# A change to a kernel

A Trainium2 kernel in raw Bass. Each change is traced through the code before it is run; then its result is given, and at the end why.

## The inputs

From the reference program:

~~~python
D_MODEL = 1024
BATCH = 1
SEQ = 512
DEPTH = 2
GRID_W = 64
CTX_LEN = 256
N_EVEN = (DEPTH + 1) // 2
N_ODD = DEPTH // 2
EPS = 1e-6
NA_HEADS = 8
NA_HEAD_DIM = 64
D_A = NA_HEADS * NA_HEAD_DIM
NA_WIN_H_MAX = 8
NA_WIN_W = 16
D_B = 512
CONV_WIDTH = 31
D_IN_AB = 3 * D_A + 2 * D_B
ML_HEADS = 8
ML_QK_DIM = 64
ML_V_DIM = 128
D_CQK = ML_HEADS * ML_QK_DIM
D_CV = ML_HEADS * ML_V_DIM
ML_SHORT_CONV = 5
ML_CHUNK = 128
D_IN_C = 2 * D_CQK + 2 * D_CV + 4 * ML_HEADS
ROPE_BASE = 10000.0
D_FF = ((math.ceil(8 * D_MODEL / 3) + 255) // 256) * 256
kernel_name = 'hybrid_na_conformer_mlstm_dit_block'
_drawn_inputs = setup_inputs
def setup_inputs(seed: int = 0) -> dict:
    key = jax.random.key(seed)
    ks = iter(jax.random.split(key, 40))
    nrm = lambda shape, s: jax.random.normal(next(ks), shape, jnp.float32) * s
    D = D_MODEL
    inp = {}
    inp['x'] = nrm((BATCH, SEQ, D), 1.0)
    inp['c'] = nrm((BATCH, D), 1.0)
    inp['ctx'] = nrm((BATCH, CTX_LEN, D), 1.0)
    inp['c_ctx'] = nrm((D,), 1.0)
    inp['ada_w'] = nrm((DEPTH, D, 6 * D), 0.5 * D ** -0.5)
    inp['ada_b'] = nrm((DEPTH, 6 * D), 0.02)
    inp['norm_mix_g'] = 1.0 + nrm((DEPTH, D), 0.02)
    inp['norm_ffn_g'] = 1.0 + nrm((DEPTH, D), 0.02)
    inp['ffn_w_gate'] = nrm((DEPTH, D, D_FF), D ** -0.5)
    inp['ffn_w_up'] = nrm((DEPTH, D, D_FF), D ** -0.5)
    inp['ffn_w_down'] = nrm((DEPTH, D_FF, D), D_FF ** -0.5)
    inp['ab_w_in'] = nrm((N_EVEN, D, D_IN_AB), D ** -0.5)
    inp['na_q_norm_g'] = 1.0 + nrm((N_EVEN, NA_HEAD_DIM), 0.02)
    inp['na_k_norm_g'] = 1.0 + nrm((N_EVEN, NA_HEAD_DIM), 0.02)
    inp['na_rpb'] = nrm((N_EVEN, NA_HEADS, 2 * NA_WIN_H_MAX - 1, 2 * NA_WIN_W - 1), 0.1)
    inp['conv_w'] = nrm((N_EVEN, CONV_WIDTH, D_B), CONV_WIDTH ** -0.5)
    inp['conv_b'] = nrm((N_EVEN, D_B), 0.02)
    inp['conv_ln_g'] = 1.0 + nrm((N_EVEN, D_B), 0.02)
    inp['conv_ln_b'] = nrm((N_EVEN, D_B), 0.02)
    inp['ab_w_out'] = nrm((N_EVEN, D_A + D_B, D), (D_A + D_B) ** -0.5)
    inp['ml_w_in'] = nrm((N_ODD, D, D_IN_C), D ** -0.5)
    inp['ml_conv_w'] = nrm((N_ODD, ML_SHORT_CONV, 2 * D_CQK), ML_SHORT_CONV ** -0.5)
    inp['ml_conv_b'] = nrm((N_ODD, 2 * D_CQK), 0.02)
    inp['ml_gate_b'] = jnp.concatenate([nrm((N_ODD, 2 * ML_HEADS), 0.1),
                                        3.0 + nrm((N_ODD, 2 * ML_HEADS), 0.5)], axis=-1)
    inp['ml_norm_g'] = 1.0 + nrm((N_ODD, D_CV), 0.02)
    inp['ml_w_out'] = nrm((N_ODD, D_CV, D), D_CV ** -0.5)
    return inp
def setup_inputs(seed=0):
    import zlib
    import numpy as np
    out = dict(_drawn_inputs(seed))
    spreads = {}
    factors = {'norm_mix_g': 8.0,
     'norm_ffn_g': 6.523,
     'na_q_norm_g': 8.0,
     'na_k_norm_g': 8.0,
     'na_rpb': 8.0,
     'conv_b': 8.0,
     'conv_ln_g': 24.254,
     'conv_ln_b': 25.829,
     'ml_conv_b': 64.0,
     'ml_norm_g': 64.0}
    for name, (base, spread) in spreads.items():
        noise = np.random.default_rng([zlib.crc32(name.encode()), seed]).standard_normal(out[name].shape)
        drawn = base * np.exp(spread * noise) if base else spread * noise
        out[name] = __import__('jax').numpy.asarray(drawn.astype(out[name].dtype))
    for name, factor in factors.items():
        out[name] = (out[name] * factor).astype(out[name].dtype)
    return out
~~~

## The kernel

This version passes the check below. Parts that the changes do not touch are left out, as marked.

~~~python
import concourse.bass as bass
from concourse import mybir
from contextlib import ExitStack
import numpy as np
D = 1024
KT = D // 128
LAT, CTX = 512, 256
T = LAT + CTX
F = 2816
FT = F // 128
GD_END = 24
GROUPS = ((0, 6), (6, 6), (12, 6), (18, 4))
# ... lines 13 to 18 left out
TAPS = 31
MTAPS = 5
EPS = 1e-6
BIG = 1e30
CH = LAT // 128
NC = T // 128
R_V = 0
R_AB = R_V + 4
R_O0 = R_AB + 16
R_F0 = R_O0 + 8
R_ML = R_F0 + 2 * PLAIN + 32
R_GATE = R_ML + 16
R_O1 = R_GATE + 8
R_F1 = R_O1 + 8
NP = R_F1 + 2 * FT + 32
NR = NP + 2 * (FT - PLAIN)
SM = {}
_at = 0
for _name, _n in (("ada_b", 96), ("mix_g", 16), ("ffn_g", 16), ("q_g", 1), ("k_g", 1), ("conv_w", 4 * TAPS),
                  ("conv_b", 4), ("ln_g", 4), ("ln_b", 4), ("mconv_w", 8 * MTAPS), ("mconv_b", 8),
                  ("mnorm_g", 8), ("c", 16)):
    SM[_name] = (_at, _at + _n)
    _at += _n
NSM = _at
CN = {}
_at = 0
for _name, _n in (("ident", 128), ("flip", 128), ("upto", 128), ("from", 128), ("pair", 128), ("ones", 128),
                  ("rot", 128), ("fold", 2), ("cos", LAT), ("sin", LAT)):
    CN[_name] = (_at, _at + _n)
    _at += _n
NCN = _at
LOG_EXP = "natural_log_exp_and_others"
KB_OFF = (0, 64, 192, 320, 448)
VSLOT = {1: 0, 2: 1, 3: 2, 5: 3, 6: 4, 0: 5, 4: 6}
VPIECES = ((1, 64, 128), (2, 192, 128), (3, 320, 128), (5, 512, 128), (6, 640, 128), (0, 0, 64), (4, 448, 64))
def key_blocks(t):
    out = [(5, 0, 128), (6, 128, 128)]
    if t < 4:
        n0 = 64 if t == 0 else 128
        n1 = 64 if t == 3 else 128
        out += sorted([(t, 256, n0), (t + 1, 256 + n0, n1)], key=lambda b: -b[2])
    return out
AB = tuple((x[0], int(x[1])) for x in "g0 u0 g1 u1 V0 q0 k0 g2 u2 V1 q1 k1 g3 u3 q2 k2 V2 q3 k3 V3".split())
AB_P = {x: p for p, x in enumerate(AB)}
AB_ROWS = tuple(R_V + hp if kind == "V" else R_AB + 4 * hp + "qkug".index(kind) for kind, hp in AB)
PRE = 10
NU = 24
# ... lines 66 to 71 stand in the diff
    return (PRE + s // 3, *SLOT_K[s % 3]) if s < 30 else None
def ended(s):
    return PRE + s // 3 if 0 <= s < 30 and s % 3 == 2 else None
def finished(U):
    return ended(2 * U), ended(2 * U - 1), ended(2 * U - 2), ended(2 * U - 3)
def kind_of(p):
    return AB[p] if p is not None else (None, None)
ORDER = ((4, 5, 0, 1, 2, 3), (5, 4, 3, 2, 1, 0))
STEP = ((2, 3, 4, 5), (5, 4, 3, 2))
NML = 24
WOVEN = 6
def gate_at(d, c):
    return (c + 2) % 6 if d == 0 else c
def unit_of(n):
    return n // 4, n % 4 // 2, n % 2
def unit_slots(n):
    if n < 12:
        i = WOVEN + n
        return ((i, 0, 4),), ((i, 4, 8),)
    return {12: (((18, 0, 6),), ((18, 6, 8), (19, 0, 4))), 13: (((19, 4, 8), (20, 0, 2)), ((20, 2, 8),)),
            14: (((21, 0, 6),), ((21, 6, 8), (22, 0, 4))), 15: (((22, 4, 8), (23, 0, 4)), ((23, 4, 8),))}[n]
def biased_count(U):
    return 8 * (U // 6) + 2 * min(U % 6 + 1, 4)
def program(nc, A, out):
    f32, f32r = mybir.dt.float32, mybir.dt.float32r
    ACT, ALU, AX = mybir.ActivationFunctionType, mybir.AluOpType, mybir.AxisListType
    ctx = ExitStack()
    with ctx:
        def sb(name, shape, dt=f32):
            return ctx.enter_context(nc.sbuf_tensor(name, shape, dt))
        def sem(name):
            return ctx.enter_context(nc.semaphore(name))
        X = sb("X", [128, KT, T])
        with nc.sbuf_tensor("h_early", [128, 2, KT * T], f32) as h_early:
            pass
        h_hi, h_lo = sb("h_hi", [128, KT, T], f32r), sb("h_lo", [128, KT, T], f32r)
        with nc.sbuf_tensor("c_early", [128, 2, KT * T], f32) as c_early:
            pass
        c_hi, c_lo = sb("c_hi", [128, KT, T], f32r), sb("c_lo", [128, KT, T], f32r)
        raw = sb("raw", [128, 2, 1024])
        with nc.sbuf_tensor("w_early", [128, 2, 2048], f32) as w_early:
            pass
        w_hi, w_lo = sb("w_hi", [128, 2, KT, 128], f32r), sb("w_lo", [128, 2, KT, 128], f32r)
        adaw = sb("adaw", [128, 2, 1024])
        small = sb("small", [128, NSM])
        const = sb("const", [128, NCN])
        mod = sb("mod", [128, 96, 2])
# ... lines 119 to 133 left out
        PS = ctx.enter_context(nc.psum_tensor("PS", [128, 8, 512], f32))
        PSf = PS[:, :, :].rearrange("p b n -> p (b n)")
        G = [PSf[:, 0:1024], PSf[:, 1024:2048]]
# ... lines 137 to 183 left out
        SUMS += [[v[:, 6:8].rearrange("p a (b n) -> p (a b) n", b=2) for v in (c_hi, c_lo)]]
# ... lines 185 to 187 left out
        SLOTS = [[x[:, j, a:a + 4] for x in (w_hi, w_lo)] for j in range(2) for a in (0, 4)]
# ... lines 189 to 223 left out
        convy = [convy012[:, 0], convy012[:, 1], convy012[:, 2], convy3]
# ... lines 225 to 234 left out
        lnt, at = carve(h_early[:, 0], 0, 4, T)
        lnm, at = carve(h_early[:, 0], at, T)
# ... lines 237 to 265 left out
        rs_r, ones_r = c_lo[0:112, 6:8, 512:768], c_hi[0:112, 7, 536:664]
# ... lines 267 to 294 left out
        wg = c_hi[:, 6, 0:512].rearrange("p (k n) -> p k n", k=KT)
        wg_hi, wg_lo = wg[:, :, 0:32], wg[:, :, 32:64]
        s_raw = [sem("raw0_loaded"), sem("raw1_loaded")]
        s_hi, s_lo, s_gemm = sem("w_hi_ready"), sem("w_lo_ready"), sem("product_done")
# ... lines 299 to 328 left out
        s_Tr, s_PT, s_O, s_ahi, s_alo = (sem("probs_transposed"), sem("probsT_ready"), sem("attn_done"),
# ... lines 330 to 332 left out
        s_lns, s_lnp, s_lna, s_lnd, s_cat = sem("ln_stat_done"), sem("ln_act"), sem("ln_rstd"), sem("ln_step"), sem("cat_ready")
# ... lines 334 to 369 left out
        def tmp(n, U, h=None):
# ... lines 371 to 373 left out
        def _(sp):
# ... lines 375 to 386 left out
            for p in range(2, 20):
                sp.wait_ge(s_lo, p - 1)
# ... lines 389 to 392 left out
            for r in (20, 21):
                sp.wait_ge(s_lo, r - 1)
# ... lines 395 to 399 left out
            for r in (22, 23):
                sp.wait_ge(s_lo, r - 1)
# ... lines 402 to 405 left out
            with sp.Fori(12, R_F0 // 2 + PLAIN) as i:
                r = sp.snap(2 * i)
                for j in range(2):
                    src = A["w"][bass.ds(sp.snap(r + j), 1)].rearrange("a p n -> p (a n)")
                    sp.wait_ge(s_lo, r + (j - 1))
                    sp.dma_start(raw[:, j], src).then_inc(s_raw[j], 16)
            R = R_F0 + 2 * PLAIN
            for g in range(len(GROUPS)):
                for q in range(FIRST[g], PAIRS[g]):
                    for c in range(2):
                        if q == FIRST[g]:
                            sp.wait_ge(s_lo, R - 1 + c)
# ... lines 418 to 424 left out
                for o in range(8):
                    if o < 2:
                        sp.wait_ge(s_bl, 7 * (PAIRS[g] - 1))
                    else:
                        sp.wait_ge(s_lo, R + o - 1)
# ... lines 430 to 432 left out
            with sp.Fori(R_ML // 2, NP // 2 - 4) as i:
                r = sp.snap(2 * i)
                for j in range(2):
                    src = A["w"][bass.ds(sp.snap(r + (j + NR - NP)), 1)].rearrange("a p n -> p (a n)")
                    sp.wait_ge(s_lo, r + (j - 1))
                    sp.dma_start(raw[:, j], src).then_inc(s_raw[j], 16)
            n = 128 * GROUPS[3][1]
            for r in range(NP - 8, NP):
                sp.wait_ge(s_lo, r - 1)
# ... lines 442 to 543 left out
        def split_hi(act, half, j, first=False, tiles=KT):
# ... lines 545 to 547 left out
            nc.scalar.activation(w_hi[:, j, 0:tiles], raw[:, j].rearrange("p (k n) -> p k n", k=KT)[:, 0:tiles],
                                 ACT.Copy).then_inc(s_hi, 1)
        def split_lo(dve, half, j, tiles=KT):
            dve.wait_ge(s_hi, 2 * half + (j + 1))
            nc.vector.tensor_tensor(w_lo[:, j, 0:tiles], raw[:, j].rearrange("p (k n) -> p k n", k=KT)[:, 0:tiles],
                                    w_hi[:, j, 0:tiles].bitcast(f32), ALU.subtract).then_inc(s_lo, 1)
# ... lines 554 to 564 left out
        def product(pe, half, j, m_hi, m_lo, cols, k_tiles=KT, hidden=None, mark=None):
            early = k_tiles if hidden is None else k_tiles - 1
            passes = [(range(early), 0), (range(early), 1), (range(early, k_tiles), 0), (range(early, k_tiles), 1)]
# ... lines 568 to 572 left out
            for x, (ks, low) in enumerate(passes):
                if x == 1:
                    pe.wait_ge(s_lo, 2 * half + (j + 1))
                if x == 2 and hidden:
                    pe.wait_ge(s_hid, hidden)
                for k in ks:
                    for w, m in ((w_lo, m_hi),) if low else ((w_hi, m_hi), (w_hi, m_lo)):
                        n += 1
                        for a, b in cols:
                            last = nc.tensor.matmul(G[j][:, a:b], w[:, j, k], m[:, k, a:b],
# ... lines 583 to 586 left out
        BOTH = ((0, LAT), (LAT, T))
# ... lines 588 to 607 left out
        LAY_COLS = (BOTH, ONLY)
        def ml_evicted(engine, i):
            engine.wait_ge(s_gf[i % 2], (R_ML + i) // 2 + 1)
        def ml_psum(i):
            return PS[:, i % 2, :] if i >= 16 else (G[1] if i == 1 else G[0])[:, 0:T]
# ... lines 613 to 623 left out
        XUP = {1: R_O0 + 8, 2: R_ML, 3: R_O1 + 8}
# ... lines 625 to 645 left out
        def _(act):
# ... lines 647 to 662 left out
            def norm_hi(w, k):
                act.wait_ge(s_nu, H_AT[w] + k + 1)
                for n, (s, a, b) in enumerate(norm_cols(w)):
# ... lines 666 to 668 left out
            def x_updated(w, o):
# ... lines 670 to 675 left out
                for p, (_, a, b) in enumerate(pieces(w)):
# ... lines 677 to 707 left out
            def ffn_first():
# ... lines 709 to 716 left out
                def gate_silu(half):
                    act.wait_ge(s_gemm, 2 * half + 1)
                    act.wait_ge(s_gf[1], half)
                    nc.scalar.activation(sg, G[0][:, 0:T], ACT.Silu).then_inc(s_gf[0], 1)
                def hidden_hi(f):
                    nc.scalar.activation(c_hi[:, f], ftmp, ACT.Copy).then_inc(s_hhi, 1)
# ... lines 723 to 752 left out
                for g, (f0, nf) in enumerate(GROUPS):
# ... lines 754 to 805 left out
            def ffn():
                R = R_F1
                def hidden(half, i):
                    act.wait_ge(s_gemm, 2 * half + 1)
                    act.wait_ge(s_gf[1], half)
                    nc.scalar.activation(sg[:, 0:LAT], G[0][:, 0:LAT], ACT.Silu).then_inc(s_gf[0], 1)
                    split_hi(act, half + 1, 0)
                    act.wait_ge(s_gf[1], half + 1)
                    nc.scalar.activation(c_hi[:, bass.ds(i, 1), 0:LAT].rearrange("p a n -> p (a n)"),
                                         ftmp[:, 0:LAT], ACT.Copy).then_inc(s_hhi, 1)
                for g, (f0, nf) in enumerate(GROUPS):
# ... lines 817 to 831 left out
            def out_proj(layer):
                R = R_O0 if layer == 0 else R_O1
# ... lines 834 to 893 left out
            def k_out(p, hp):
# ... lines 895 to 899 left out
                for b, n in enumerate((8, 16, 16, 16, 8)):
# ... lines 901 to 924 left out
            def ab_out(p):
                kind, hp = kind_of(p)
                if kind in ("q", "k", "g"):
                    {"q": q_out, "k": k_out, "g": g_out}[kind](p, hp)
                if kind == "V":
                    v_out(hp)
            def ab_square(p):
                kind, hp = kind_of(p)
# ... lines 933 to 949 left out
            def attn_hi(U):
                act.wait_ge(s_O, U + 1)
                dst, src = attn_views(c_hi, U)
# ... lines 953 to 955 left out
                    ada_load(a)
            def ada_rows_out(r):
                act.wait_ge(s_adm, 16 + 2 * r + 2)
                if r:
                    act.wait_ge(s_ads, 4 + r)
                nc.scalar.activation(adr_m, PS[:, 3, 256:384], ACT.Copy).then_inc(s_adr, 1)
            split_next(2)
            ab_out(0)
            g_sigmoid(0)
            split_next(3)
            split_next(4)
            ab_out(2)
            g_sigmoid(2)
            split_next(5)
            split_next(6)
            ab_out(4)
            ada_round(0)
            split_next(7)
            ab_out(5)
            qk_square(5, 0)
            qk_rstd(0)
            split_next(8)
            ab_out(6)
            qk_square(6, 1)
            split_next(9)
            ab_out(7)
            qk_rstd(1)
            g_sigmoid(7)
            split_next(10)
            exponentials(0)
            for U in range(NU):
                a, b, a1, b2 = finished(U)
                if U == 0:
                    v_out(1)
                ab_out(b)
                if 1 <= U <= ADA_R:
                    ada_rows_out(U - 1)
                if U <= 15:
                    probs_out(U)
                if U + 1 < NU:
                    exponentials(U + 1)
                if U > 15:
                    probs_out(U)
                if U in LATE:
                    r = LATE[U]
                    act.wait_ge(s_adm, 36 + 4 * r)
# ... lines 1002 to 1007 stand in the diff
                        qk_rstd(2 * hp + (kind == "k"))
                if U == 0:
                    split_next(11)
                if b is not None:
# ... lines 1012 to 1018 stand in the diff
                        act.wait_ge(s_lnd, 2 * i + 2)
                        nc.scalar.activation(lnt[:, i, 0:LAT], convy[i][:, 0:LAT], ACT.Square).then_inc(s_lnp, 1)
                        nc.scalar.activation(lnt[:, i, LAT:T], convy[i][:, 542:798], ACT.Square).then_inc(s_lnp, 1)
                attn_hi(U)
                if a is not None:
                    split_next(a + 2)
                if U + 1 < ADA_R:
                    ada_round(U + 1)
                if U == 21:
                    act.wait_ge(s_conv, 4 * TAPS)
                    act.wait_ge(s_sc, 8)
                    act.wait_ge(s_vX, 4)
                    act.wait_ge(s_bx, 64)
                    act.wait_ge(s_ads, 4 + ADA_R)
                    act.dma_start(X[:], A["xT"]).then_inc(s_x, 16)
                if U == 18:
                    act.wait_ge(s_lns, 2)
                    nc.scalar.activation(lnm, PSf[:, 0:T], ACT.Ln, scale=1.0 / 512, bias=eps[:]).then_inc(s_lna, 1)
                    act.wait_ge(s_lna, 1)
                    nc.scalar.activation(lnm, lnm, ACT.Exp, scale=-0.5).then_inc(s_lna, 1)
            nc.scalar.preload_act_table(ACT.Silu)
            for i in range(4):
                act.wait_ge(s_lnd, 8 + 2 * i + 2 if i < 2 else 16)
                if i >= 2:
                    act.wait_ge(s_cat, i - 1)
                nc.scalar.activation(lno[:, i % 2], lnt[:, i], ACT.Silu, scale=sm("ln_g", i), bias=sm("ln_b", i)).then_inc(s_lna, 1)
                act.wait_ge(s_lna, 2 * i + 3)
                nc.scalar.activation(c_hi[:, 4 + i], lno[:, i % 2], ACT.Copy).then_inc(s_lna, 1)
            out_proj(0)
            ffn_first()
            act.dma_start(x_spill, X[:, :, 0:LAT]).then_inc(s_spill, 16)
            pieces_hi(2, 18)
            def ml_split(i):
                split_hi(act, (R_ML + i) // 2, i % 2)
            def ml_out(i):
                act.wait_ge(s_gemm, R_ML + i + 1)
                src, hp, x = ml_psum(i), i // 4, i % 4
                if i >= 16:
                    nc.scalar.activation(og[:, i - 16], src, ACT.Copy).then_inc(s_gf[i % 2], 1)
                elif x == 0:
                    if hp:
                        act.wait_ge(s_mcv, 10 * hp - 5)
                    else:
                        act.wait_ge(s_pad, 12)
                    nc.scalar.activation(qpad[:, 2:2 + LAT], src[:, 0:LAT], ACT.Copy).then_inc(s_gf[i % 2], 1)
                elif x == 1:
# ... lines 1065 to 1119 left out
            def o_hi(o):
                act.wait_ge(s_otmp, o + 1)
                nc.scalar.activation(c_hi[:, o, 0:LAT], otmp[:, o % 2], ACT.Copy).then_inc(s_ohi, 1)
# ... lines 1123 to 1206 left out
        def _(dve):
# ... lines 1208 to 1279 left out
            def residual(half, j, o, gate, segs, first=None):
                dve.wait_ge(s_gemm, 2 * half + (j + 1))
                dve.wait_ge(s_gf[j], half)
                for s, a, b in segs:
                    xs = X[:, bass.ds(o, 1), a:b].rearrange("p a n -> p (a n)")
                    gv = mod[:, bass.ds(o + gate, 1), s:s + 1].rearrange("p a n -> p (a n)")
                    i = V.scalar_tensor_tensor(out=xs, in0=G[j][:, a:b], scalar=gv, in1=xs, op0=ALU.mult, op1=ALU.add)
                    i.then_inc(s_gf[j] if b == segs[-1][2] else first or s_xpart, 1)
            def ffn_first():
# ... lines 1289 to 1295 left out
                def gated(half):
                    dve.wait_ge(s_gf[0], half + 1)
                    dve.wait_ge(s_gemm, 2 * half + 2)
                    V.tensor_tensor(ftmp, G[1][:, 0:T], sg, ALU.mult).then_inc(s_gf[1], 1)
                def hidden_lo(f, at):
                    dve.wait_ge(s_hhi, f + 1)
                    V.tensor_tensor(c_lo[:, at], ftmp, c_hi[:, at].bitcast(f32), ALU.subtract).then_inc(s_hid, 1)
# ... lines 1303 to 1388 left out
                for g, (f0, nf) in enumerate(GROUPS):
# ... lines 1390 to 1455 left out
            def ffn():
                R = R_F1
                def hidden(half, i, n):
# ... lines 1459 to 1461 left out
                    V.tensor_tensor(ftmp[:, 0:LAT], G[1][:, 0:LAT], sg[:, 0:LAT], ALU.mult).then_inc(s_gf[1], 1)
                    dve.wait_ge(s_hhi, n + 1)
                    V.tensor_tensor(c_lo[:, bass.ds(i, 1), 0:LAT].rearrange("p a n -> p (a n)"), ftmp[:, 0:LAT],
                                    c_hi[:, bass.ds(i, 1), 0:LAT].bitcast(f32).rearrange("p a n -> p (a n)"),
                                    ALU.subtract).then_inc(s_hid, 1)
                dve.wait_ge(s_mod, 28)
                for g, (f0, nf) in enumerate(GROUPS):
# ... lines 1469 to 1490 left out
            def out_proj(layer, segs):
                R = R_O0 if layer == 0 else R_O1
# ... lines 1493 to 1545 left out
            def conv_steps(n):
                for _ in range(n):
                    i, j = cs[0] // TAPS, cs[0] % TAPS
                    y, src, w = convy[i], glus[i % 2][:, j:j + SPAN], sm("conv_w", TAPS * i + j)
                    if j:
                        dve.wait_ge(s_conv, cs[0])
                        V.scalar_tensor_tensor(out=y, in0=src, scalar=w, in1=y, op0=ALU.mult, op1=ALU.add)\
                            .then_inc(s_conv, 1)
                    else:
                        evicted(dve, AB_P["u", i])
                        V.tensor_scalar(y, src, w, sm("conv_b", i), ALU.mult, ALU.add).then_inc(s_conv, 1)
                    cs[0] += 1
            def glu_out(p, i):
                g, dst = ab_dst(p), glus[i % 2]
                evicting(dve, p)
                dve.wait_ge(s_sg, i + 1)
                if i >= 2:
                    assert cs[0] >= TAPS * (i - 1)
                    dve.wait_ge(s_conv, TAPS * (i - 1))
                V.tensor_tensor(dst[:, 15:15 + LAT], g[:, 0:LAT], sgm[:, 0:LAT], ALU.mult)
                V.tensor_tensor(dst[:, 557:557 + CTX], g[:, LAT:T], sgm[:, LAT:T], ALU.mult).then_inc(s_gf[p % 2], 1)
            def qk_scale(m):
                dst, gn = (qBs, kBs)[m % 2][:, m // 2 % 2], (qg8[:], sm("k_g", 0))[m % 2]
                dve.wait_ge(s_rs, m + 1)
                V.scalar_tensor_tensor(out=dst, in0=dst, scalar=gn, in1=sq, op0=ALU.mult, op1=ALU.mult).then_inc(s_sc, 1)
            def biased_max(U):
                hp, t, nk = U // 6, U % 6, keys(U)
                dve.wait_ge(s_S, U + 1)
                if t < 4:
                    dve.wait_ge(s_bx, 16 * hp + 16)
                    if U >= 2:
                        dve.wait_ge(s_Tr, U - 1)
                    kind = (0, 1, 1, 2)[t]
                    for h in (1, 0):
                        V.tensor_tensor_reduce(out=Pb[:, U % 2, h, 0:nk], in0=PS[:, 4 + h, 0:nk],
                                               in1=bx[h][:, BX[kind]:BX[kind] + nk], scale=1.0, scalar=-3e38,
                                               op0=ALU.add, op1=ALU.max, accum_out=tmp(0, U, h)).then_inc(s_mx, 1)
                    dve.wait_ge(s_mx, biased_count(U))
                    V.tensor_scalar(tmp(1, U), tmp(0, U), -1.0, None, ALU.mult).then_inc(s_neg, 1)
                else:
                    V.tensor_reduce(out=tmp(1, U), in_=PS[:, 4:6, 0:nk], axis=AX.X, op=ALU.max, negate=True)\
                        .then_inc(s_neg, 1)
            def normalise(U):
                dve.wait_ge(s_E, 2 * U + 2)
                V.reciprocal(tmp(3, U), tmp(2, U)).then_inc(s_rr, 1)
                if U < SCALED:
                    return
                dve.wait_ge(s_rr, U + 1)
                dve.wait_ge(s_Tr, U - 1)
                for h in (1, 0):
                    V.tensor_scalar(dg[:, U % 2, h], ident, tmp(3, U, h), None, ALU.mult).then_inc(s_Pn, 1)
            def attn_lo(U):
                dve.wait_ge(s_ahi, U + 1)
                dst, src = attn_views(c_lo, U)
                hi, _ = attn_views(c_hi, U)
                V.tensor_tensor(dst, src, hi.bitcast(f32), ALU.subtract).then_inc(s_alo, 1)
            def ln_centre(i):
# ... lines 1603 to 1608 stand in the diff
            dve.wait_ge(s_f2, 1)
            dve.wait_ge(s_const, 16)
            for a in range(2):
                V.tensor_copy(fold2[64 * a:64 * a + 64, 2 * a:2 * a + 2], cn("fold")[64 * a:64 * a + 64]).then_inc(s_f2, 1)
            dve.wait_ge(s_zero, 4)
            glu_out(1, 0)
            split_rest(3)
            conv_steps(4)
            split_rest(4)
            conv_steps(5)
            glu_out(3, 1)
            split_rest(5)
            conv_steps(6)
            split_rest(6)
            conv_steps(5)
            split_rest(7)
            v_in(0)
            conv_steps(5)
            qk_scale(0)
            conv_steps(2)
            split_rest(8)
            conv_steps(6)
            split_rest(9)
            qk_scale(1)
            conv_steps(5)
            glu_out(8, 2)
            split_rest(10)
            biased_max(0)
            conv_steps(2)
# ... lines 1638 to 1649 stand in the diff
                    if kind_of(p)[0] == "V":
                        v_in(kind_of(p)[1])
                        early = 0
                if a1 is not None or U == 0:
                    split_rest(a1 + 2 if U else 11)
                    early = min(taps, 1)
                conv_steps(early)
                if U + 1 < NU:
                    normalise(U + 1)
                if b is not None:
                    split_rest(b + 2)
                for p in (a1, b2):
                    kind, hp = kind_of(p)
                    if kind in ("q", "k"):
# ... lines 1664 to 1673 stand in the diff
                if U in LATE:
# ... lines 1675 to 1688 stand in the diff
            dve.wait_ge(s_amod, 5)
            dve.wait_ge(s_lnd, 16)
            for i in range(4):
                dve.wait_ge(s_lna, 2 * i + 4)
                V.tensor_tensor(c_lo[:, 4 + i], lno[:, i % 2], c_hi[:, 4 + i].bitcast(f32), ALU.subtract).then_inc(s_cat, 1)
            dve.wait_ge(s_x, 16)
            out_proj(0, norm_cols(0))
            norm(1)
            ffn_first()
            dve.wait_ge(s_amod, 6)
            norm(2)
            dve.wait_ge(s_mod, 26)
            gain(3, sm("ffn_g", 8, 8))
            g2 = [0]
            def step(i):
                g2[0] += 1
                i.then_inc(s_g2, 1)
                dve.wait_ge(s_g2, g2[0])
            cos, sin = cn("cos"), cn("sin")
            mc, st, dn = [0], [0], [0]
            def chain(i, sm_, n):
                n[0] += 1
                i.then_inc(sm_, 1)
                dve.wait_ge(sm_, n[0])
            def ml_split(i):
                split_lo(dve, (R_ML + i) // 2, i % 2)
            def short_conv(hp, x, j0=0, j1=MTAPS):
                pad, y, n = ((qpad, qs, LAT), (kpad, ks, LAT + 4 + CTX))[x]
                for j in range(j0, j1):
                    w = sm("mconv_w", MTAPS * (4 * x + hp) + j)
                    if j == 0:
                        ml_evicted(dve, 4 * hp + x)
                        i = V.tensor_scalar(y, pad[:, 0:n], w, None, ALU.mult)
                    else:
                        i = V.scalar_tensor_tensor(out=y, in0=pad[:, j:j + n], scalar=w, in1=y, op0=ALU.mult, op1=ALU.add)
                    chain(i, s_mcv, mc)
            def rope(hp):
                if hp:
                    dve.wait_ge(s_ha, 2 * hp - 1)
                for x, (y, bank, sc) in enumerate(((qs, 2, 0.125), (ks, 3, 1.0))):
                    z = qkr[:, hp % 2, x]
                    dve.wait_ge(s_rot, 2 * hp + x + 1)
                    V.scalar_tensor_tensor(out=mt, in0=PS[:, bank, :], scalar=sc, in1=sin, op0=ALU.mult, op1=ALU.mult)\
                        .then_inc(s_rope, 1)
                    V.scalar_tensor_tensor(out=z, in0=y[:, 0:LAT], scalar=sc, in1=cos, op0=ALU.mult, op1=ALU.mult)\
                        .then_inc(s_rope, 1)
# ... lines 1735 to 1811 left out
            def o_lo(o):
                dve.wait_ge(s_ohi, o + 1)
                V.tensor_tensor(c_lo[:, o, 0:LAT], otmp[:, o % 2], c_hi[:, o, 0:LAT].bitcast(f32), ALU.subtract)\
# ... lines 1815 to 1928 left out
        def _(pe):
            MM = nc.tensor.matmul
            def norm_sum(w):
                pe.wait_ge(s_nacc, 6 * w + 6)
                if w in (1, 2):
                    for p, (_, a, b) in enumerate(pieces(w)):
                        MM(sum_view(w, p), ones, nacc[:, a:b], start=True, stop=False)
                    for p, (_, a, b) in enumerate(pieces(w)):
# ... lines 1937 to 1948 left out
            def first_pair(w, half, cols, k0=0, k1=KT):
                if k0 == 0:
                    pe.wait_ge(s_lo, 2 * half + 2)
# ... lines 1952 to 1954 left out
                if w == 1:
                    for p, (_, a, b) in enumerate(pieces(w)):
                        steps = [(k, j) for k in range(KT - 2) for j in range(2)]
                        steps += [(k, j) for j in range(2) for k in (KT - 2, KT - 1)]
                        for k, j in steps:
                            pe.wait_ge(s_h, H_AT[w] + 8 * p + k + 1)
                            for n, (x, m) in enumerate(((w_hi, h_hi), (w_hi, h_lo), (w_lo, h_hi))):
                                last = MM(G[j][:, a:b], x[:, j, k], m[:, k, a:b],
# ... lines 1963 to 1971 left out
                for k, j in steps:
                    pe.wait_ge(s_h, H_AT[w] + k + 1)
                    for n, (x, m) in enumerate(((w_hi, h_hi), (w_hi, h_lo), (w_lo, h_hi))):
                        for a, b in cols[j]:
                            last = MM(G[j][:, a:b], x[:, j, k], m[:, k, a:b],
# ... lines 1977 to 1990 left out
            def ada_four(ws, bank, at=0):
                for k in range(KT):
                    for q, w in enumerate(ws):
# ... lines 1994 to 2029 left out
            def ffn_first():
                R = R_F0
                ada_gap(1)
                first_pair(1, R // 2, (BOTH, BOTH))
                product(pe, R // 2 + 1, 0, h_hi, h_lo, BOTH)
                product(pe, R // 2 + 1, 1, h_hi, h_lo, BOTH, mark=s_b12)
                R += 2 * PLAIN
                for g, (f0, nf) in enumerate(GROUPS):
                    for q in range(FIRST[g], PAIRS[g]):
                        for b in range(7):
                            block(q, b)
                    pe.wait_ge(s_hid, f0 + nf - 1)
                    for o in range(8):
                        product(pe, (R + o) // 2, o % 2, c_hi, c_lo, BOTH, nf, f0 + nf)
                        if g == 3:
                            continue
                        if o in (1, 4):
                            r = 2 + 2 * g + o // 3
                            pe.wait_ge(s_adr, 16 + r)
                            pe.wait_ge(s_mod, 16 + r)
                            for i in range(4):
                                pe.wait_ge(s_adf[i], 16 * (r - 1))
                            ada_four(adaf, 4)
                        elif o in (2, 5):
                            r = 2 + 2 * g + o // 3
                            pe.wait_ge(s_adr, 17 + r)
                            ada_turned(adr_f[:, 0:128], ADQ)
                    R += 8
            def ffn():
                R = R_F1
                ada_gap(3)
                first_pair(3, R // 2, (ONLY, ONLY))
                for g, (f0, nf) in enumerate(GROUPS):
                    with pe.Fori(1 if g == 0 else 0, nf) as i:
                        half = pe.snap(i + R // 2)
                        product(pe, half, 0, h_hi, h_lo, ONLY)
                        product(pe, half, 1, h_hi, h_lo, ONLY)
                    R += 2 * nf
                    hid = FT + f0 + nf
                    pe.wait_ge(s_hid, hid - 1)
                    with pe.Fori(0, 4) as i:
                        half = pe.snap(i + R // 2)
                        for j in range(2):
                            product(pe, half, j, c_hi, c_lo, ONLY, nf, hid)
                    R += 8
            def cat_pair():
                pe.wait_ge(s_lo, R_O0 + 2)
                pe.wait_ge(s_lnd, 8)
                pe.wait_ge(s_lna, 1)
                pe.wait_ge(s_mod, 16)
                pe.wait_ge(s_alo, NU - 1)
                steps = [(k, j) for k in range(4) for j in range(2)] + [(k, j) for j in range(2) for k in range(4, 8)]
                for k, j in steps:
                    if k < 4:
                        pe.wait_ge(s_alo, NU if k == 3 else 6 * k + 6)
# ... lines 2085 to 2091 stand in the diff
                        last.then_inc(s_gemm, 1)
            def gate_pair():
                steps = [(k, 0) for k in range(6)] + [(k, 1) for k in range(3)] + [(6, 0), (7, 0)] + [(k, 1) for k in range(3, 8)]
                for k, j in steps:
                    if k == 0:
                        pe.wait_ge(s_lo, R_O1 + j + 1)
                        pe.wait_ge(s_gf[j], R_O1 // 2)
                    pe.wait_ge(s_ocat, k + 1)
                    for n, (x, m) in enumerate(((w_hi, c_hi), (w_hi, c_lo), (w_lo, c_hi))):
                        last = MM(G[j][:, 0:LAT], x[:, j, k], m[:, k, 0:LAT], start=(k == 0 and n == 0),
                                  stop=(k == KT - 1 and n == 2))
                    if k == KT - 1:
                        last.then_inc(s_gemm, 1)
            def out_proj(layer):
                R = R_O0 if layer == 0 else R_O1
                if layer == 0:
                    cat_pair()
                else:
                    gate_pair()
                with pe.Fori(1, 4) as i:
                    half = pe.snap(i + R // 2)
                    for j in range(2):
                        product(pe, half, j, c_hi, c_lo, LAY_COLS[layer])
            def first_quarter(n, *js):
                for j in js:
                    for low in range(2):
                        pe.wait_ge((s_hi, s_lo)[low], j + 1)
                        for k in (2 * n, 2 * n + 1):
                            pe.wait_ge(s_h, k + 1)
                            for x, m in (((w_lo, h_hi),) if low else ((w_hi, h_hi), (w_hi, h_lo))):
                                for a, b in BOTH:
                                    last = MM(G[j][:, a:b], x[:, j, k], m[:, k, a:b], start=(k == 0 and m is h_hi and not low),
                                              stop=(k == KT - 1 and low == 1))
                    if n == 3:
                        last.then_inc(s_gemm, 1)
            pe.wait_ge(s_eps, 2)
            for k in (0, 2, 4, 6, 7):
                if k == 6:
                    pe.wait_ge(s_nsq, 8)
                else:
                    pe.wait_ge(s_nacc, {0: 1, 2: 2, 4: 4, 7: 6}[k])
                for a, b in BOTH:
                    last = MM(SSA[:, a:b], ones_0, sq0[k][:, a:b], start=(k == 0), stop=(k == KT - 1))
            last.then_inc(s_nss, 1)
            pe.wait_ge(s_sT, 1)
            for n in range(4):
                pe.wait_ge(s_ada0[n], 32)
# ... lines 2139 to 2156 left out
            def ab_product(p, k0=0, k1=KT):
# ... lines 2158 to 2162 left out
                for low in range(2):
                    if low and k0 == 0:
                        pe.wait_ge(s_lo, p + 1)
                    for k in range(k0, k1):
                        for n, (w, m) in enumerate(((w_lo, h_hi),) if low else ((w_hi, h_hi), (w_hi, h_lo))):
                            for a, b in BOTH:
# ... lines 2169 to 2172 left out
            def qk_sum(m):
                pe.wait_ge(s_sq, m + 1)
                for a, b in BOTH:
                    last = MM((SSA if m < 2 else SSR)[:, a:b], cn("pair"), sq[:, a:b], start=True, stop=True)
                last.then_inc(s_ss, 1)
            def scores(U):
# ... lines 2179 to 2188 left out
                for h, hr in enumerate(heads):
                    last = MM(PS[:, 4 + h, 0:CTX], q[hr, 128 * t:128 * t + 128], k[hr, LAT:T], start=True, stop=True)
                if t < 4:
                    k0, k1 = KB_OFF[t], (KB_OFF + (LAT,))[t + 2]
                    for h, hr in enumerate(heads):
# ... lines 2194 to 2196 left out
            def transpose_probs(U):
                for h in (1, 0):
# ... lines 2199 to 2201 left out
                    elif U and U <= TAIL:
                        pe.wait_ge(s_alo, U)
# ... lines 2204 to 2207 left out
                    for n, (b, c, _) in enumerate(key_blocks(U % 6)):
# ... lines 2209 to 2214 left out
            def attend(U):
# ... lines 2216 to 2219 left out
                if U > TAIL:
                    pe.wait_ge(s_alo, U - 1)
# ... lines 2222 to 2224 left out
                for n, (b, _, _) in enumerate(blocks):
# ... lines 2226 to 2231 left out
                ab_product(p)
            transpose_v(pe, 0)
            ab_product(6, 0, 4)
            pe.wait_ge(s_v, 2)
            qk_sum(0)
            ab_product(6, 4, 8)
            ab_product(7)
            qk_sum(1)
            ab_product(8)
            scores(0)
            ab_product(9)
            evicted(pe, 8)
            for U in range(NU):
                if U + 1 < NU:
                    scores(U + 1)
                transpose_probs(U)
                a, b, a1, b2 = finished(U)
                m = vi = None
                for p in (a1, b2, AB_P["V", 1] if U == 1 else None):
                    kind, hp = kind_of(p)
                    if kind in ("q", "k"):
                        m = 2 * hp + (kind == "k")
                        pe.wait_ge(s_adr, 4 + min(U, ADA_R))
                        qk_sum(m)
                    if kind == "V":
                        vi = hp
                        pe.wait_ge(s_adr, 4 + min(U, ADA_R))
                        transpose_v(pe, vi)
                if U == 15:
                    pe.wait_ge(s_conv, 4 * TAPS)
                    evicted(pe, 19)
                    for i in range(4):
                        MM(PSf[:, 0:LAT], ones, convy[i][:, 0:LAT], start=(i == 0), stop=(i == 3))
                        last = MM(PSf[:, LAT:T], ones, convy[i][:, 542:798], start=(i == 0), stop=(i == 3))
                    last.then_inc(s_lns, 1)
                if U == 18:
                    pe.wait_ge(s_mod, 13)
                    pe.wait_ge(s_lnd, 8)
                    for i in range(4):
                        pe.wait_ge(s_lnp, 2 * i + 2)
                        for a, b in BOTH:
                            last = MM(PSf[:, a:b], ones, lnt[:, i, a:b], start=(i == 0), stop=(i == 3))
                    last.then_inc(s_lns, 1)
                part = slot_part(2 * U)
                if part:
                    ab_product(*part)
                if U in LATE:
                    r = LATE[U]
                    pe.wait_ge(s_adL[r % 2], 64 * (r // 2) + 64)
                    if r == 1:
                        pe.wait_ge(s_lna, 1)
# ... lines 2283 to 2288 stand in the diff
                    ada_turned(adr_l, ADL)
                if 1 <= U <= ADA_R:
                    pe.wait_ge(s_adr, 4 + U)
                    if U == 1:
                        pe.wait_ge(s_f2, 3)
                    ada_two_turned()
                if U < ADA_R:
                    if m is not None:
                        pe.wait_ge(s_ln, m + 1)
                    if vi is not None:
                        pe.wait_ge(s_v, 2 * vi + 2)
                    for j in range(2):
                        pe.wait_ge(s_adl[j], 16 * U + 16)
                    ada_two((adaw[:, 0], adaw[:, 1]))
                part = slot_part(2 * U + 1)
                if part:
                    ab_product(*part)
            out_proj(0)
            norm_sum(1)
            ffn_first()
            norm_sum(2)
            pe.wait_ge(s_gf[0], R_ML // 2)
            ada_gap(2)
            def gate_logits(k, p):
                a, b = pieces(2)[p][1:]
                for n, m in enumerate((h_hi, h_lo)):
                    last = MM(PSf[0:64, 2048 + a:2048 + b], wg[:, k], m[:, k, a:b],
                              start=(k == 0 and n == 0), stop=(k == KT - 1 and n == 1))
                if k == KT - 1 and p == 1:
                    last.then_inc(s_g1, 1)
            def first_ml(j, k, p):
                a, b = pieces(2)[p][1:]
                for n, (x, m) in enumerate(((w_hi, h_hi), (w_hi, h_lo), (w_lo, h_hi))):
                    last = MM(G[j][:, a:b], x[:, j, k], m[:, k, a:b],
                              start=(k == 0 and n == 0), stop=(k == KT - 1 and n == 2))
                if k == KT - 1 and p == 1:
                    last.then_inc(s_gemm, 1)
            def gates_spread():
                pe.wait_ge(s_g3, 1)
                for c in range(NC):
                    for d in range(2):
                        at = 96 * d + 16 * gate_at(d, c)
                        pick = fold4[0:64].rearrange("p (a d h) -> p d a h", a=2, d=2)[:, d]
                        last = MM(PS[:, 6, at:at + 16].rearrange("p (a h) -> p a h", a=2), gT[0:64, 128 * c:128 * c + 128],
                                  pick, start=True, stop=True)
                last.then_inc(s_g1, 1)
            pe.wait_ge(s_wgl, 1)
            pe.wait_ge(s_gz, 3)
            pe.wait_ge(s_lo, R_ML + 2)
# ... lines 2338 to 2358 left out
            def ml_product(i, k0=0, k1=KT):
                dst = ml_psum(i)
                if k0 == 0:
                    pe.wait_ge(s_lo, R_ML + i + 1)
# ... lines 2363 to 2365 left out
                for k in range(k0, k1):
                    for n, (w, m) in enumerate(((w_hi, h_hi), (w_hi, h_lo), (w_lo, h_hi))):
                        for a, b in ONLY if i >= 16 or i % 4 == 0 else BOTH:
# ... lines 2369 to 2372 left out
            def rotate(hp):
# ... lines 2374 to 2378 left out
                for x, y in enumerate((qs, ks)):
# ... lines 2380 to 2601 left out
~~~

## The check

Each version is built for the chip and then run in the instruction-level simulator with its race detector on. The run must end, and the outputs must be finite and agree with the reference within bounds. A version can fail by a data race, a semaphore race, a deadlock, NaN or inf, wrong values, a read of memory that it has not written, or a refusal by the build. The simulator fills memory that was never written with NaN and refuses most reads of bytes that still belong to an earlier tile.

## Change 1, to the kernel above

~~~diff
--- before.py
+++ after.py
@@ -66,6 +66,7 @@
 SLOT_K = ((0, 3), (3, 6), (6, 8))
 ADA_R = 8
 LATE = {17: 0, 19: 1, 20: 2, 21: 3}
+EARLY_K = {22: (0, 1), 23: (2,)}
 TAIL = 17
 SCALED = 16
 def slot_part(s):
@@ -1002,6 +1003,9 @@
                     act.wait_ge(s_ads, 12 + r)
                     nc.scalar.activation(adr_l, PS[:, 1, 256:384], ACT.Copy).then_inc(s_adr, 1)
                 ab_square(b)
+                out_first = kind_of(b2)[0] in ("q", "k")
+                if out_first:
+                    ab_out(a)
                 for p in (a1, b2):
                     kind, hp = kind_of(p)
                     if kind in ("q", "k"):
@@ -1012,7 +1016,8 @@
                     split_next(b + 2)
                 if kind_of(a1)[0] == "g":
                     g_sigmoid(a1)
-                ab_out(a)
+                if not out_first:
+                    ab_out(a)
                 ab_square(a)
                 if U in (16, 17):
                     for i in range(2 * U - 32, 2 * U - 30):
@@ -1603,6 +1608,11 @@
                 for y, m in ((convy[i][:, 0:LAT], PSf[:, 0:LAT]), (convy[i][:, 542:798], PSf[:, LAT:T])):
                     V.scalar_tensor_tensor(out=y, in0=m, scalar=-1.0 / 512, in1=y, op0=ALU.mult, op1=ALU.add)\
                         .then_inc(s_lnd, 1)
+            def ln_scaled(i):
+                dve.wait_ge(s_lna, 2)
+                dve.wait_ge(s_lnp, 8)
+                for (a, b), y in (((0, LAT), convy[i][:, 0:LAT]), ((LAT, T), convy[i][:, 542:798])):
+                    V.tensor_tensor(lnt[:, i, a:b], y, lnm[:, a:b], ALU.mult).then_inc(s_lnd, 1)
             split_rest(2)
             dve.wait_ge(s_q8, 1)
             V.memset(fold2[:], 0.0).then_inc(s_f2, 1)
@@ -1638,12 +1648,20 @@
             normalise(0)
             conv_steps(4)
             TAPS_AT = 6 * (5,) + 5 * (6,) + 4 * (5,)
+            late_taps = 0
             for U in range(NU):
                 a, b, a1, b2 = finished(U)
                 if kind_of(b)[0] == "u":
                     glu_out(b, kind_of(b)[1])
                 if U + 1 < NU:
                     biased_max(U + 1)
+                conv_steps(late_taps)
+                if U in (16, 17):
+                    if U == 16:
+                        dve.wait_ge(s_lns, 1)
+                    ln_centre(2 * U - 32)
+                if U in (20, 21):
+                    ln_scaled(2 * U - 40)
                 taps = TAPS_AT[U] if U < len(TAPS_AT) else 0
                 early = min(taps, 2)
                 for p in (a1, b2, AB_P["V", 1] if U == 1 else None):
@@ -1664,10 +1682,10 @@
                         qk_scale(2 * hp + (kind == "k"))
                 before = min(1, taps - early)
                 conv_steps(before)
-                if U in (15, 16):
-                    dve.wait_ge(s_lns, 1)
-                    ln_centre(2 * U - 30)
-                    ln_centre(2 * U - 29)
+                if U in (16, 17):
+                    ln_centre(2 * U - 31)
+                if U in (20, 21):
+                    ln_scaled(2 * U - 39)
                 if 1 <= U <= ADA_R:
                     dve.wait_ge(s_ads, 4 + U)
                     mod_add(14 + 2 * U, 2, ADM.rearrange("p (a s) -> p a s", s=2))
@@ -1675,14 +1693,9 @@
                     r = LATE[U]
                     dve.wait_ge(s_ads, 13 + r)
                     mod_add(32 + 4 * r, 4, ADL.rearrange("p (a s) -> p a s", s=2))
-                if U in (19, 20):
-                    dve.wait_ge(s_lna, 2)
-                    dve.wait_ge(s_lnp, 8)
-                    for i in range(2 * U - 38, 2 * U - 36):
-                        for (a, b), y in (((0, LAT), convy[i][:, 0:LAT]), ((LAT, T), convy[i][:, 542:798])):
-                            V.tensor_tensor(lnt[:, i, a:b], y, lnm[:, a:b], ALU.mult).then_inc(s_lnd, 1)
                 attn_lo(U)
-                conv_steps(taps - early - before)
+                late_taps = taps - early - before if U == 5 else 0
+                conv_steps(taps - early - before - late_taps)
             assert cs[0] == 4 * TAPS, cs[0]
             dve.wait_ge(s_mod, 16)
             gain(1, sm("ffn_g", 0, 8))
@@ -2085,7 +2098,7 @@
                     else:
                         pe.wait_ge(s_cat, k - 3)
                     for n, (x, m) in enumerate(((w_hi, c_hi), (w_hi, c_lo), (w_lo, c_hi))):
-                        for a, b in BOTH:
+                        for a, b in BOTH[1:] if j == 0 and k < 3 else BOTH:
                             last = MM(G[j][:, a:b], x[:, j, k], m[:, k, a:b],
                                       start=(k == 0 and n == 0), stop=(k == KT - 1 and n == 2))
                     if k == KT - 1:
@@ -2283,6 +2296,13 @@
                     if r:
                         pe.wait_ge(s_mod, 12 + r)
                     ada_four(LATE_W[r % 2], 1, 256)
+                if U in EARLY_K:
+                    pe.wait_ge(s_lo, R_O0 + 1)
+                    pe.wait_ge(s_lna, 1)
+                    pe.wait_ge(s_alo, 18)
+                    for k in EARLY_K[U]:
+                        for n, (x, m) in enumerate(((w_hi, c_hi), (w_hi, c_lo), (w_lo, c_hi))):
+                            MM(G[0][:, 0:LAT], x[:, 0, k], m[:, k, 0:LAT], start=(k == 0 and n == 0), stop=False)
                 attend(U)
                 if U in LATE:
                     pe.wait_ge(s_adr, 13 + LATE[U])
~~~

### Trace

1. Hunks in order.
 - Constants: adds `EARLY_K = {22: (0, 1), 23: (2,)}`.
 - ACT loop: when `b2` is a q or k, `ab_out(a)` moves ahead of `qk_rstd`. It touches `s_gemm`, `s_gf`, `s_rs`, `s_ln`.
 - DVE: new helper `ln_scaled(i)`, with the same body as the removed block.
 - DVE loop top: `late_taps`, then `ln_centre(2U-32)` at U = 16, 17 and `ln_scaled(2U-40)` at U = 20, 21.
 - DVE loop middle: `ln_centre(2U-31)` and `ln_scaled(2U-39)` replace the pairs at U = 15, 16. They read `PSf[:, 0:T]` (banks 0 and 1) and update `convy`.
 - DVE loop end: the `lnt` scaling at U = 19, 20 goes, and U = 5 defers some taps.
 - PE `cat_pair`: for j = 0, k < 3 only columns LAT:T remain.
 - PE loop: at U = 22, 23 matmuls go into `G[0][:, 0:LAT]`, bank 0.

2. ACT reorder. `a` and `b2` coexist when 2U mod 3 = 2. U = 4 gives b2 = 11 (k1), a = 12 (g3). U = 7 gives b2 = 13 (u3), so no move. U = 10 gives k2 and a = 16 (V2). U = 13 gives q3 and a = 18 (k3). Can the earlier wait for product `a` block `qk_rstd` for ever? PE issues `qk_sum(m)`, then `slot_part(2 * U)`, which finishes `a`, and only afterwards `pe.wait_ge(s_ln, m + 1)`. Product `a` therefore does not need `qk_rstd`, and no cycle shows.

3. Does the reorder lose an ordering on the q/k sum in PSUM? At U = 13 the next `qk_sum(7)` waits `s_sq` 8. That comes from `ab_square(18)`, still after `qk_rstd(6)` on ACT. At U = 10, DVE `qk_scale(5)` waits `s_rs` 6 before it reaches `attn_lo(10)`, which makes `s_alo` 11, and PE's `transpose_probs(11)` waits for that, so V2's transposes at U = 11 follow `qk_rstd(5)`. At U = 4 the `s_ln` wait remains, since 4 < ADA_R. The bodies of `g_out`, `k_out` and `v_out` are mostly left out. Nothing printed fails here.

4. Taps. At U = 5 `taps` is 5 and the remainder goes to the top of U = 6 through `conv_steps(late_taps)`. U = 6 resets `late_taps` to 0 at its end. The total is unchanged, so `assert cs[0] == 4 * TAPS` holds. A `glu_out` at U = 6 would come before the deferred taps: b = `ended(11)` = 13 is u3, so `glu_out(13, 3)` asserts `cs[0] >= 62`.
 Taps before the loop: 4+5+6+5+5+2+6+5+2+4 = 44. U = 0 to 4 add 25, giving 69, so the assert holds. The write reuses `glus[1]`, which conv i = 1 reads for taps 31 to 61, and `dve.wait_ge(s_conv, 62)` covers it. The deferred taps are all beyond 69, and i = 2 reads `glus[0]`. This closes.

5. Liveness of the moved centring. `ln_centre(0)` at U = 16 waits `s_lns` 1, given by PE at U = 15. ACT's squares at U = 16 need `s_lnd` 2 and 4, given by centring 0 and 1 in DVE's U = 16. Centring 1 follows `normalise(17)`, which needs `s_E` 36 from `exponentials(17)`, already issued by ACT earlier in its U = 16. U = 17 likewise reaches `s_lnd` 8 before PE's U = 18 wait. No deadlock.

6. What orders the moved bank reads against PE? `ln_centre` reads `PSf[:, LAT:T]`, which is bank 1, columns 0:256. At U = 17, `LATE` gives r = 0, and PE issues `ada_four(LATE_W[r % 2], 1, 256)`, writing bank 1 from column 256. Its printed waits are `pe.wait_ge(s_adL[r % 2], 64 * (r // 2) + 64)`, then `if r == 1: pe.wait_ge(s_lna, 1)` and `if r: pe.wait_ge(s_mod, 12 + r)`. For r = 0 only the weight load counts, `s_adL[0]` ≥ 64.

7. Before the change, was that write ordered after the reads? Centring 2 and 3 sat in DVE's U = 16, ahead of `attn_lo(16)`, whose increment makes `s_alo` 17. PE's `transpose_probs(17)` has `elif U and U <= TAIL: pe.wait_ge(s_alo, U)`, which is `s_alo` ≥ 17 with TAIL = 17. So all reads of the sums ended before `ada_four` at U = 17.

8. After the change, centring 2 follows `biased_max(18)` in DVE's U = 17 and centring 3 follows `normalise(18)`. Both precede `attn_lo(17)`, which makes `s_alo` 18. PE at U = 17 waits only for 17. `biased_max(18)` needs `s_S` 19 from `scores(18)`, at the head of PE's U = 17. Thus DVE enters centring while PE goes through transposes into `ada_four`. No printed wait joins `s_lnd` 6 or 8 to this write; the first PE wait on `s_lnd` 8 is at U = 18. The operands are different columns of one bank across the same partitions. The Trainium skill's PSUM page states that a TensorE write and a VectorE read on the same bank and quadrant at once collide even at disjoint columns, and that guarding must go by bank.

9. Could the passing code be showing that such sharing is harmless? Its waits argue otherwise. The r = 1 `ada_four` waits `s_lna` 1, the Ln that reads bank 1 columns 0:256. The U = 18 sums wait `s_mod` 13, the mod update after r = 0. Both pairs, as printed, concern different columns of bank 1. The `s_adL` loads might carry a hidden dependence, since their issue is left out, but nothing printed ties them to `s_lnd`. ACT's `PS[:, 1, 256:384]` copy at U = 17 also has no wait on centring, a second unguarded pairing of engines on bank 1.

10. `ln_scaled` at U = 20, 21. `s_lna` 2 and `s_lnp` 8 are waited. Total `s_lnd` is 8 + 8 = 16, matching the later `dve.wait_ge(s_lnd, 16)`. ACT's waits 8+2i+2 match the order i = 0, 1. `lnt` squares are read by PE's U = 18 sum, and `s_lna` 2 lies behind `s_lns` 2, so the overwrite is ordered.

11. Early projection. Row 20 sits in `w_hi[:, 0]`, with `s_lo` ≥ 21. `s_alo` ≥ 18 finishes head pairs 0 to 2 of `c_hi` and `c_lo`. Bank 0's last shown reader is Ln, closed by `s_lna` 1. `start=True` occurs once at k = 0 in bank 0. `cat_pair` starts bank 1 at its own k = 0 and adds to bank 0 from k = 3. `attend`'s output bank is left out. The printed part adds up correctly.

12. Weighing. The semaphore counts, the taps and the split accumulation close. The fault met first is at U = 17: PE's r = 0 `ada_four` writes bank 1 unordered with DVE's `ln_centre(2)` and `ln_centre(3)` reads. The lost `s_alo` 17 ordering is the cause, and the timing makes overlap likely. The forecast is a PSUM bank conflict reported as a data race.

Verdict before the run: it fails with a data race (chance of passing: 14 in 100).

### Result

The version failed with a data race.

~~~text
PsumBankConflict: PSUM bank conflict (core 0): DVE READ(PS) and the earlier PE WRITE(PS) both use PSUM bank 1, partitions 0-31, and nothing orders them: the earlier instruction is PE instruction #1607 and engine DVE is only synchronized with PE instructions through #1586.
Prior Instruction I-8703 :  PE Matmult out=[dt.float32@PS_set+768:[[4096, 32], [1, 128]]] in=[dt.float32@h_early_set+8192:[[12288, 128], [1, 128]], dt.float32@sT_set+128:[[256, 128], [1, 32]]] start_tensor_calc=False stop_tensor_calc=False tile_size=(128, 32) tile_position=(0, 0) 
Current Instruction I-3835 : DVE TensorScalarPtr out=[dt.float32@c_early_set+11354:[[12288, 128], [1, 256]]] in=[dt.float32@PS_set+512:[[4096, 128], [1, 256]], -0.001953125, dt.float32@c_early_set+11354:[[12288, 128], [1, 256]]] op0=AluOpType.mult reverse0=False op1=AluOpType.add reverse1=False apply_transpose=False is_tensor_scalar_addr=False is_scalar_tensor_tensor=True is_tensor_tensor_scan=False negate_second_output=False  update:S[ln_step]++1
Prior Instruction Traceback:
  File 
~~~

## Trying a fix

Steps 6 to 8 found this fault: PE #1607, the first late `ada_four`, writes bank 1 at `PS_set+768`; DVE's centring reads `PS_set+512`. DVE's knowledge of PE ends at #1586. PE needs `s_lnd` 8 before r = 0; later rounds already wait for the Ln. The traceback is cut.

~~~diff
--- before.py
+++ after.py
@@ -2296,4 +2296,6 @@
                     if r:
                         pe.wait_ge(s_mod, 12 + r)
+                    if r == 0:
+                        pe.wait_ge(s_lnd, 8)
                     ada_four(LATE_W[r % 2], 1, 256)
                 if U in EARLY_K:
~~~

All eight centring steps now end before PE writes bank 1, and ACT's copy follows through `s_adm`. No cycle shows: `ln_centre(3)` needs `scores(18)`, issued earlier, and `exponentials(18)`, which ACT issues ahead of its late-row wait. The left-out waits of `exponentials` remain a risk, as do the bank used by `ADL` and the early projection at U = 22, neither of which the first run reached. The printed counts favour a pass. Chance of passing: 80 in 100.

The patched version passed the check.

The run confirms that `pe.wait_ge(s_lnd, 8)` at r = 0 is enough for the check; it was not run on a chip. The patch cures the fault and keeps every moved centring. It gives up PE's freedom to start `ada_four` at U = 17 during centring. The forecast's "neither of which the first run reached" holds for U = 22, since PE's U = 18 waits for `s_lnd` 8.

## Why change 1 failed

In the passing kernel both reads preceded `attn_lo(16)`, and `pe.wait_ge(s_alo, U)` in `transpose_probs(17)` let the write follow them. That protection was indirect, and it went when the reads moved one trip later.

The deciding rule is the bank conflict, and the Trainium skill's PSUM page agrees: disjoint columns of one bank and quadrant still collide. On a chip an overlap raises `PSUM_COLLISION` and can corrupt the read; that was not run.

The trace in hindsight. The forecast was right, for the right cause; steps 6 to 8 decided it. Step 1 is wrong in one bullet: only the `ln_centre` calls replace the pairs at U = 15, 16, read `PSf` and update `convy`; `ln_scaled` replaces the scaling at U = 19, 20, reads `convy` and `lnm`, and writes `lnt`. Recounted: 44 + 80 = 124 taps, `s_lnd` 8 + 8 = 16, `s_E` 36, `s_S` 19.

Step 9's doubt that hidden `s_adL` loads might order the pair is settled by "nothing orders them". Its second pairing, ACT's `adr_l` copy of bank 1 against the centring, is closed in the patched version: the copy follows an `ada_four` that now waits for `s_lnd` 8. Steps 3, 9 and 11 leaned partly on left-out bodies, and step 7 on an `elif` whose first branch is left out. The patched version keeps the ACT reorder, the deferred taps, the early projection and all the moved centrings, which supports steps 2, 4, 5 and 11 in the simulator only.

To carry over. When a read of a PSUM bank moves to a later loop trip, find what ordered it against another engine's accesses to the same bank and quadrant, even at disjoint columns. Check that the new place still comes before the increment that the other engine waits for, or add a wait that orders the pair, as the patch does.
